# A change to a kernel

A Trainium2 kernel in raw Bass. Each change is traced through the code before it is run; then its result is given, and at the end why.

## The inputs

From the reference program:

~~~python
D_MODEL = 1024
BATCH = 1
SEQ = 256
DEPTH = 2
MEM_LEN = 256
EPS = 1e-6
SB_HEADS = 8
SB_HEAD_DIM = 64
SB_WIDTH = SB_HEADS * SB_HEAD_DIM
SB_BLOCK = 128
GLA_HEADS = 4
GLA_DK = 64
GLA_DV = 128
GLA_KW = GLA_HEADS * GLA_DK
GLA_VW = GLA_HEADS * GLA_DV
GLA_GATE_RANK = 16
GLA_GATE_TAU = 16.0
GLA_CHUNK = 64
CA_HEADS = 4
CA_HEAD_DIM = 128
CA_WIDTH = CA_HEADS * CA_HEAD_DIM
N_BRANCH = 3
IN_SPLITS = (SB_WIDTH, SB_WIDTH, SB_WIDTH, GLA_KW, GLA_KW, GLA_VW, GLA_GATE_RANK, GLA_VW, CA_WIDTH, N_BRANCH * D_MODEL)
IN_WIDTH = 3 * SB_WIDTH + 2 * GLA_KW + 2 * GLA_VW + GLA_GATE_RANK + CA_WIDTH + N_BRANCH * D_MODEL
D_FF = 2816
N_EXPERTS = 8
TOP_K = 2
D_FF_EXPERT = 3584
N_DENSE = (DEPTH + 1) // 2
N_MOE = DEPTH // 2
kernel_name = 'hybrid_sb_gla_memxattn_moe_trunk'
_drawn_inputs = setup_inputs
def setup_inputs(seed: int = 0) -> dict:
    key = jax.random.key(seed)
    ks = jax.random.split(key, 24)
    f32 = jnp.float32
    L = DEPTH
    def nrm(k, shape, fan_in):
        return jax.random.normal(k, shape, f32) * (fan_in ** -0.5)
    def gain(k, shape):
        return 1.0 + 0.1 * jax.random.normal(k, shape, f32)
    return {
        'x': jax.random.normal(ks[0], (BATCH, SEQ, D_MODEL), f32),
        'mem': jax.random.normal(ks[1], (BATCH, MEM_LEN, D_MODEL), f32),
        'mix_norm_g': gain(ks[2], (L, D_MODEL)),
        'w_in': nrm(ks[3], (L, D_MODEL, IN_WIDTH), D_MODEL),
        'sb_q_g': gain(ks[4], (L, SB_HEAD_DIM)),
        'sb_k_g': gain(ks[5], (L, SB_HEAD_DIM)),
        'gla_a_up': nrm(ks[6], (L, GLA_GATE_RANK, GLA_KW), GLA_GATE_RANK),
        'gla_a_b': 0.1 * jax.random.normal(ks[7], (L, GLA_KW), f32),
        'gla_o_g': gain(ks[8], (L, GLA_DV)),
        'ca_q_g': gain(ks[9], (L, CA_HEAD_DIM)),
        'ca_k_g': gain(ks[10], (L, CA_HEAD_DIM)),
        'mem_norm_g': gain(ks[11], (L, D_MODEL)),
        'w_mem_kv': nrm(ks[12], (L, D_MODEL, 2 * CA_WIDTH), D_MODEL),
        'w_br_sb': nrm(ks[13], (L, SB_WIDTH, D_MODEL), SB_WIDTH),
        'w_br_gla': nrm(ks[14], (L, GLA_VW, D_MODEL), GLA_VW),
        'w_br_ca': nrm(ks[15], (L, CA_WIDTH, D_MODEL), CA_WIDTH),
        'w_out': nrm(ks[16], (L, D_MODEL, D_MODEL), D_MODEL),
        'ffn_norm_g': gain(ks[17], (L, D_MODEL)),
        'ff_w_gate_up': nrm(ks[18], (N_DENSE, D_MODEL, 2 * D_FF), D_MODEL),
        'ff_w_down': nrm(ks[19], (N_DENSE, D_FF, D_MODEL), D_FF),
        'moe_w_router': nrm(ks[20], (N_MOE, D_MODEL, N_EXPERTS), D_MODEL),
        'moe_w_gate_up': nrm(ks[21], (N_MOE, N_EXPERTS, D_MODEL, 2 * D_FF_EXPERT), D_MODEL),
        'moe_w_down': nrm(ks[22], (N_MOE, N_EXPERTS, D_FF_EXPERT, D_MODEL), D_FF_EXPERT),
    }
def setup_inputs(seed=0):
    import zlib
    import numpy as np
    out = dict(_drawn_inputs(seed))
    spreads = {}
    factors = {'ca_q_g': 2.844}
    for name, (base, spread) in spreads.items():
        noise = np.random.default_rng([zlib.crc32(name.encode()), seed]).standard_normal(out[name].shape)
        drawn = base * np.exp(spread * noise) if base else spread * noise
        out[name] = __import__('jax').numpy.asarray(drawn.astype(out[name].dtype))
    for name, factor in factors.items():
        out[name] = (out[name] * factor).astype(out[name].dtype)
    return out
~~~

## The kernel

This version passes the check below. Parts that the changes do not touch are left out, as marked.

~~~python
from contextlib import ExitStack
import concourse.bass as bass
from concourse import mybir
F32 = mybir.dt.float32
F32R = mybir.dt.float32r
I32 = mybir.dt.int32
U32 = mybir.dt.uint32
ALU = mybir.AluOpType
ACT = mybir.ActivationFunctionType
AX = mybir.AxisListType
P = 128
SEQ, DM, MEM = 256, 1024, 256
NT = SEQ // P
KT = DM // P
LAYERS = 2
EPS = 1e-6
BW = 512
SB_HEADS, SB_DH = 8, 64
GLA_HEADS, GLA_DK, GLA_DV, GLA_CHUNK, GATE_RANK, GATE_TAU = 4, 64, 128, 64, 16, 16.0
CA_HEADS, CA_DH = 4, 128
BRANCHES = 3
D_FF, EXPERTS, D_EXP = 2816, 8, 3584
# ... lines 23 to 28 left out
RAW, SPLIT = 5, 5
# ... lines 30 to 34 left out
EXP_RAW, LOAD = 21, 3
# ... lines 36 to 39 left out
FF_BLOCKS = [(c, min(BW, D_FF - c)) for c in range(0, D_FF, BW)]
FF_PARTS = [FF_BLOCKS[:3], FF_BLOCKS[3:]]
FF_KT = 3 * BW // P
STEP = [(c, min(DM, D_EXP - c)) for c in range(0, D_EXP, DM)]
STEPS = len(STEP)
GU = [KT * 2 * w // EXP_SLAB for _, w in STEP]
DN = [w // P * DM // EXP_SLAB for _, w in STEP]
EXP_SLABS = sum(GU) + sum(DN)
SINGLE_SLOTS = 2
SINGLE = SINGLE_SLOTS * EXP_SLABS
END = EXP_SLABS - 2 * LOAD
HT = DM // P
LANE, LANES = 32, 4
PAIR, HALVES = 2 * LANE, 2
OUT = DM // LANES
HT_END = STEP[-1][1] // P
# ... lines 56 to 61 left out
def is_first(i):
    return type(i) is int and i == 0
WIDE_BLOCKS, FEW_BLOCKS = 3, 2
CAP, FEW = WIDE_BLOCKS * LANE, FEW_BLOCKS * LANE
BLOCKS_AT = (3, 2, 3, 2, 3, 3, 2)
# ... lines 67 to 70 left out
TURNS = 4
# ... lines 72 to 75 left out
        self.name, self.layer, self.kind, self.lhs = name, layer, kind, lhs
# ... lines 77 to 89 left out
    table = []
    def add(name, layer, kind, lhs, slabs, width, banks, taker):
        p = Product(name, layer, kind, lhs, slabs, width, banks, taker)
        p.first = sum(len(q.slabs) for q in table)
        p.end = p.first + len(slabs)
        p.before = [q for q in table if q.banks & banks][-3:]
        p.nth = sum(q.taker == taker for q in table) + 1
        table.append(p)
    pairs = [frozenset((0, 1)), frozenset((2, 3))]
    four = frozenset(range(4))
    turn = [0]
    def cols(name, layer, w, c, width, lhs, taker, pair=None):
# ... lines 102 to 135 left out
def trunk(nc, x_in, mem_in, mix_norm_g, w_in, sb_q_g, sb_k_g, gla_a_up, gla_a_b, gla_o_g, ca_q_g,
          ca_k_g, mem_norm_g, w_mem_kv, w_br_sb, w_br_gla, w_br_ca, w_out, ffn_norm_g, ff_gate_up,
          ff_down, moe_router, moe_slabs, out):
    table = product_table(w_in, w_mem_kv, (w_br_sb, w_br_gla, w_br_ca), w_out, ff_gate_up[0],
                          ff_down[0])
# ... lines 141 to 143 left out
    memory_in = mem_in[0].rearrange("(t p) d -> p t d", p=P)
    result = out[0].rearrange("(t p) d -> p t d", p=P)
    with ExitStack() as ctx:
        def sb(name, shape, dt=F32):
            return ctx.enter_context(nc.sbuf_tensor(name, shape, dt))
        def sem(name):
            return ctx.enter_context(nc.semaphore(name))
# ... lines 151 to 163 left out
        topu = sb("topu", [P, NT, EXPERTS], U32)
        route_w = sb("route_w", [P, KT, EXPERTS])
        route_g = sb("route_g", [P, KT])
        hn = sb("hn", [P, NT, DM])
        with ExitStack() as trunk_only:
# ... lines 169 to 188 left out
            xt0 = early("xt0", [P, 2, KT, SEQ], F32R)
# ... lines 190 to 196 left out
        yf = sb("yf", [P, 2, WIDE_BLOCKS * OUT], F32R)
        hs = sb("hs", [P, WIDE_BLOCKS * STEP[0][1] // LANES])
        xf = sb("xf", [P, WIDE_BLOCKS * OUT])
        hf = sb("hf", [P, 2, WIDE_BLOCKS * STEP[0][1] // LANES])
        sel = sb("sel", [P, NT, CAP])
        selT = sb("selT", [P, WIDE_BLOCKS, SEQ], F32R)
# ... lines 203 to 207 left out
        exp_slots = [exp_raw[:, n, :] for n in range(EXP_RAW)] + [exp_extra[:, :]]
# ... lines 209 to 236 left out
        def sm(a, *dims):
            n = 1
            for d in dims:
                n *= d
            v = small[:, a:a + n]
            return v if len(dims) == 1 else v.rearrange("p (a b) -> p a b", b=dims[1])
        E = EXPERTS
# ... lines 244 to 250 stand in the diff
        count, key, rank, cap, few = (sm(240 + 8 * i, E) for i in range(5))
        base = sm(288, OVER)
        pos, comb = sm(296, NT, E), sm(312, NT, E)
        ahead_of = sm(328, E, E)
        slot_pos, slot_comb = sm(400, NT, SLOTS + 1), sm(432, NT, SLOTS + 1)
        before, excess, start_at = sm(464, E), sm(472, E), sm(480, E)
        mk, mtmp = sm(496, SLOTS, E), sm(608, SLOTS, E)
        pos_now, row_no = small[:, 744:744 + NT], small[:, 748:748 + WIDE_BLOCKS]
        pair_row = small[:, 751:752]
        iota_e, rank_of_slot, order = sm(720, E), sm(728, E), sm(736, OVER)
        pa = ctx.enter_context(nc.psum_tensor("pa", [P, 4 * BW], F32))
        ps = ctx.enter_context(nc.psum_tensor("ps", [P, 4 * BW], F32))
        raw_ready = [sem(f"raw_ready{i}") for i in range(RAW)]
        hi_ready, lo_ready, slab_used = sem("hi_ready"), sem("lo_ready"), sem("slab_used")
        taken = {"act": sem("act_took"), "dve": sem("dve_took"), "rows": sem("tile_took")}
# ... lines 266 to 272 stand in the diff
        consts = sem("consts")
        norm_sq, norm_ms, norm_rs, norm_done = (sem(f"norm_{n}") for n in ("sq", "ms", "rs", "done"))
        turn_ready, turn_hi, turn_lo = sem("turn_ready"), sem("turn_hi"), sem("turn_lo")
        head_ms, head_rs, head_scaled, head_done = (sem(f"head_{n}") for n in (
            "ms", "rs", "scaled", "done"))
        sb_sp, sb_uu, sb_um, sb_min, sb_exp, sb_wm, sb_hi, sb_tri, sb_u_hi, sb_u_lo = (
            sem(f"sb_{n}") for n in ("softplus", "u", "u_masked", "arg", "weight", "weight_masked",
                                     "hi", "tri", "u_hi", "u_lo"))
        gla_lg, gla_la, gla_exp, gla_dec, gla_sc, gla_zero, gla_mask, gla_state, \
            gla_o, gla_scaled, gla_hi = (sem(f"gla_{n}") for n in (
                "lg", "la", "exp", "dec", "scores", "zero", "masked", "states", "o",
                "scaled", "hi"))
        ca_max, ca_exp, ca_scaled, ca_pt, ca_ptv, ca_hi = (sem(f"ca_{n}") for n in (
            "max", "exp", "scaled", "pT_act", "pT_dve", "hi"))
        branch_lo = sem("branch_lo")
        merge_step = sem("merge_step")
        ff_h, ff_hi, ff_lo = (sem(f"ff_{n}") for n in ("h", "hi", "lo"))
        act_step, dve_step, pool_step = sem("act_step"), sem("dve_step"), sem("pool_step")
        r_const, r_assign, r_gap, r_wd, r_table = (sem(f"route_{n}") for n in (
# ... lines 292 to 299 left out
        e_silu, e_h, e_turned, y_ready, scattered, added = (sem(n) for n in (
# ... lines 301 to 307 left out
        last_half_ready = sem("last_half_ready")
        def load_ready(i, j):
# ... lines 310 to 313 left out
            each = sum(n < END for n in range(j % EXP_RAW, EXP_SLABS, EXP_RAW))
            return i * (16 * each) + 16 * (known + j // EXP_RAW + 1 - each * len(BLOCKS_AT))
        def place(i, j):
            n = i * EXP_SLABS + j if type(i) is int else SINGLE
            return PLACES[(n + TURN) % FIRST_RAW if n < SINGLE else j % EXP_RAW]
        def wait_slab(pe, i, j):
            if type(i) is int and i * EXP_SLABS + j < SINGLE:
                n = i * EXP_SLABS + j
                pe.wait_ge(first_ready[n % FIRST_RAW], 16 * (n // FIRST_RAW + 1))
            elif j >= END and type(i) is not int:
                pe.wait_ge(end_ready[j - END], i * 16 + 16 * (1 - len(BLOCKS_AT)))
            elif j % LOAD == 0:
                pe.wait_ge(more_ready[j % EXP_RAW // LOAD], load_ready(i, j))
# ... lines 327 to 333 left out
        def banks_before(i):
            known = min(i, len(BLOCKS_AT)) if type(i) is int else len(BLOCKS_AT)
            return sum(len(token_banks(n, b)) for n, b in enumerate(BLOCKS_AT[:known])) + (i - known)
        def lanes_wide(s):
# ... lines 338 to 354 stand in the diff
            return a[g * LANE:(g + 1) * LANE]
        def raw_slot(j):
            return w_raw[:, j % RAW, :]
# ... lines 358 to 371 left out
        def in_order(side_work, product, alone):
            waiting = []
            def side():
                while waiting:
                    try:
                        next(waiting[0][1])
                        return
                    except StopIteration:
                        waiting.pop(0)
            def finish(name=None):
                while waiting and (name is None or any(n == name for n, _ in waiting)):
                    side()
            alone["start"]()
            for p in table:
                if p.name == "mem_k":
                    finish()
                    alone["x_norm"](p.layer)
                    waiting.insert(0, ("x_turn", alone["x_turn"](p.layer)))
                elif p.name == "sb_q":
                    finish("x_turn")
                elif p.name in ("branch0", "branch1", "branch2"):
                    finish({"branch0": "sb", "branch1": "gla", "branch2": "ca"}[p.name])
# ... lines 394 to 407 stand in the diff
        NORMED = ("mem_k", "sb_q", "sb_k", "ca_q")
        def split_slabs(p, splits_until, side, take, edge):
            for g, group in enumerate(p.groups):
# ... lines 411 to 472 left out
        def hidden_tile(p):
            c = [q for q in table if q.name == "ff_up"].index(p)
            part = [x for x in FF_PARTS if FF_BLOCKS[c] in x][0]
            return (FF_BLOCKS[c][0] - part[0][0]) // P
        @block.sync
        def _(sp):
# ... lines 479 to 525 left out
            def single_slabs(e, i, js):
                for j in js:
                    sp.wait_ge(slab_used, i * EXP_SLABS + (PRE + j + 1 - FIRST_RAW))
                    sp.dma_start(exp_slots[place(i, j)], moe_slabs[bass.ds(e, 1), j // LOAD, :, j % LOAD, :]
                                 .rearrange("e p n -> (e p) n"))\
                        .then_inc(first_ready[(i * EXP_SLABS + j) % FIRST_RAW], 16)
            def expert_slabs(e, i):
                end = EXP_SLABS if type(i) is int else END
                for j in range(0, end, LOAD):
                    sp.wait_ge(slab_used, i * EXP_SLABS + (PRE + j + LOAD - EXP_RAW))
                    n, at = j % EXP_RAW, place(i, j)
# ... lines 537 to 540 left out
                for j in range(end, EXP_SLABS):
                    sp.wait_ge(slab_used, i * EXP_SLABS + (PRE + j + 1 - EXP_RAW))
# ... lines 543 to 547 left out
                    sp.dma_start(dst[:, 0:DM], src[:, 0:DM]).then_inc(end_ready[j - END], 16)
                    sp.dma_start(dst[:, DM:], src[:, DM:]).then_inc(last_half_ready, 16)
            first = first_slabs()
# ... lines 551 to 556 stand in the diff
                    with nc.allow_non_contiguous_dma(reason="1024 numbers, once"):
                        sp.dma_start(route_g[:, :],
                                     ffn_norm_g[LAYERS - 1].rearrange("(k p) -> p k", p=P))\
# ... lines 560 to 562 left out
                if s >= RAW:
                    sp.wait_ge(lo_ready, s - RAW + 1)
                sp.dma_start(raw_columns(s), src).then_inc(raw_ready[s % RAW], 16)
# ... lines 566 to 586 left out
        def _(pool):
            steps = 0
            def link(ins):
                nonlocal steps
                steps += 1
                ins.then_inc(pool_step, 1)
                pool.wait_ge(pool_step, steps)
# ... lines 594 to 637 left out
            def inverse_root(rstd=nrstd):
                nonlocal norms
                for t in range(NT):
                    norms += 1
                    pool.wait_ge(norm_ms, norms)
# ... lines 643 to 651 stand in the diff
                    link(pool.memset(a_up[:, :, :], 0.0))
                    mixer_gains(0)
# ... lines 654 to 656 left out
            def x_turn(l):
                yield
                yield
                yield
# ... lines 661 to 668 stand in the diff
                    side()
                if p.name in NORMED:
# ... lines 671 to 742 left out
            def side_work(p):
                l = p.layer
                for name in side_names(p):
# ... lines 746 to 754 stand in the diff
            for g in range(2, LANES):
                link(pool.tensor_tensor(route_pick, route_pick, ident[:, g * LANE:g * LANE + E],
# ... lines 757 to 779 left out
        def _(act):
            steps = 0
            def link(ins):
                nonlocal steps
                steps += 1
                ins.then_inc(act_step, 1)
                act.wait_ge(act_step, steps)
# ... lines 787 to 814 left out
            def square(src, t, last=False):
                if last and t == 0:
                    act.wait_ge(turn_lo, turns)
# ... lines 818 to 824 left out
            def turned(dst, banks, t):
                nonlocal turns
                turns += 1
                act.wait_ge(turn_ready, turns)
                act.activation(dst[:, 0, :, t * P:(t + 1) * P],
                               banks[:, t * DM:(t + 1) * DM].rearrange("p (k t) -> p k t", k=KT),
                               ACT.Copy).then_inc(turn_hi, 1)
            def start():
                act.dma_start(mem_rows[:, :], mem_norm_g.rearrange("l (k p) -> (l k) p", p=P))\
                    .then_inc(mem_rows_loaded, 16)
                for s in range(FIRST_ACT):
                    act.dma_start(raw_columns(s), flat[s]).then_inc(raw_ready[s % RAW], 16)
                turned(xt0, ps, 0)
# ... lines 838 to 848 stand in the diff
                    act.wait_ge(x_loaded, 16)
                for t in range(NT):
                    if l > 0:
                        act.wait_ge(taken["rows"], residual("ff_down", l - 1, t))
# ... lines 853 to 860 left out
            def x_turn(l):
# ... lines 862 to 869 left out
            def ffn_norm(l):
                act.wait_ge(taken["rows"], residual("out", l, 1))
                square(xs[:, 1, :], 1)
            def route_left(t, turns):
                act.wait_ge(route_turned, turns)
                act.activation(route_x[:, t, LEFT_K, :], turned_half(t, LEFT), ACT.Copy)\
# ... lines 876 to 881 stand in the diff
                elif (p.name, at) == ("out", "tile0"):
                    act.wait_ge(taken["rows"], residual("out", p.layer, 0))
# ... lines 884 to 895 left out
            def product(p, side, finish):
# ... lines 897 to 920 left out
                if p.name == "gla_a":
                    at = min(p.banks) * BW
# ... lines 923 to 1062 left out
            def side_work(p):
                l = p.layer
                for name in side_names(p):
# ... lines 1066 to 1073 stand in the diff
                    .then_inc(route_copied, 1)
            route_copy(0)
            act.wait_ge(taken["rows"], residual("out", LAYERS - 1, 1))
# ... lines 1077 to 1081 left out
            def output(n, blocks):
                act.wait_ge(slab_used, n * EXP_SLABS + PRE)
                act.activation(yf[:, 0, 0:blocks * OUT], ps[:, 0:blocks * OUT], ACT.Copy)\
                    .then_inc(y_hi, 1)
            def expert(i, blocks, blocks_ago, blocks_next):
# ... lines 1087 to 1089 left out
                for s in range(STEPS):
                    used += GU[s]
# ... lines 1092 to 1098 stand in the diff
            act.wait_ge(r_table, 1)
            slots = act.value_load(slot_i[0:1, 0:1], min_val=EXPERTS, max_val=SLOTS)
            for i in range(1, len(BLOCKS_AT)):
# ... lines 1102 to 1104 left out
            act.wait_ge(slab_used, slots * EXP_SLABS + PRE)
# ... lines 1106 to 1109 left out
        def _(dve):
            steps = 0
            def link(ins):
                nonlocal steps
                steps += 1
                ins.then_inc(dve_step, 1)
                dve.wait_ge(dve_step, steps)
# ... lines 1117 to 1158 left out
            def turned(dst, banks, t):
                nonlocal turns
                turns += 1
                dve.wait_ge(turn_hi, turns)
                dve.tensor_tensor(
                    dst[:, 1, :, t * P:(t + 1) * P],
                    banks[:, t * DM:(t + 1) * DM].rearrange("p (k t) -> p k t", k=KT),
                    dst[:, 0, :, t * P:(t + 1) * P].bitcast(F32), ALU.subtract)\
                    .then_inc(turn_lo, 1)
                if banks is ps and t == NT - 1:
                    dve.wait_ge(turn_lo, turns)
                    dve.sem_inc(side_free, 1)
            def start():
                dve.wait_ge(mem_rows_turned, 1)
                dve.tensor_copy(mem_gain[:, :], gain_columns).then_inc(mem_gain_ready, 1)
                dve.wait_ge(mem_gain_ready, 1)
                turned(xt0, ps, 0)
# ... lines 1176 to 1186 stand in the diff
                    dve.wait_ge(x_loaded, 16)
                for t in range(NT):
                    mean_square(t)
                if l > 0:
                    dve.wait_ge(turn_ready, turns)
# ... lines 1192 to 1200 left out
            def x_turn(l):
# ... lines 1202 to 1209 left out
            def ffn_norm(l):
# ... lines 1211 to 1223 left out
            def route_scale(t, turns):
                nonlocal norms
                dve.wait_ge(norm_rs, norms + t + 1)
                dve.wait_ge(route_turned, turns)
                dve.tensor_scalar(hn[:, t, :], hn[:, t, :], nrstd[:, t:t + 1], None, ALU.mult)\
# ... lines 1229 to 1234 stand in the diff
                elif (p.name, at) == ("out", "tile0"):
                    for half in (LEFT, RIGHT):
                        route_gain(p.layer, 0, half)
# ... lines 1238 to 1241 left out
            def take(p, t):
# ... lines 1243 to 1246 left out
                elif not last_out(p):
                    dve.wait_ge(slab_used, p.end)
# ... lines 1249 to 1261 left out
                    dve.sem_inc(taken["rows"], 1)
# ... lines 1263 to 1290 left out
            def product(p, side, finish):
# ... lines 1292 to 1506 left out
            def side_work(p):
                l = p.layer
                for name in side_names(p):
# ... lines 1510 to 1517 stand in the diff
                link(dve.max(top[:, t, :], scores))
                link(dve.max_index(topu[:, t, :], top[:, t, :], scores))
            route_right(1, 3)
# ... lines 1521 to 1531 stand in the diff
            norms += NT
            dve.wait_ge(route_pos, 1)
# ... lines 1534 to 1541 left out
            def turn_tokens(i, blocks):
                for n, part in enumerate(token_banks(i, blocks)):
                    at, w = token_column(i, part[0]), len(part) * OUT
                    dve.wait_ge(gathered, banks_before(i) + (n + 1))
                    dve.transpose(xf[:, part[0] * OUT:part[0] * OUT + w], ps[:, at:at + w])\
                        .then_inc(x_ready, 1)
# ... lines 1548 to 1550 left out
            dve.tensor_tensor(wd, wd, nrstd[:, :], ALU.mult).then_inc(r_gap, 1)
            def slot_tables():
# ... lines 1553 to 1558 left out
                pairs = [P, E, E]
# ... lines 1560 to 1624 left out
            def add_slot(i):
                dve.wait_ge(scattered, i)
                for t in range(NT):
                    dve.scalar_tensor_tensor(out=xs_lane[:, t], in0=by_lane[:, :, t, :],
                                             scalar=slot_comb[:, t, column(i)],
                                             in1=xs_lane[:, t], op0=ALU.mult, op1=ALU.add)\
                        .then_inc(added, 1)
# ... lines 1632 to 1638 stand in the diff
                name_positions(i + 1)
                if not is_first(i):
# ... lines 1641 to 1646 left out
            def expert(i, blocks, blocks_ago, blocks_next):
# ... lines 1648 to 1650 left out
                for s in range(STEPS):
                    if s == 0 and is_first(i):
                        slot_tables()
# ... lines 1654 to 1661 stand in the diff
                    if s == 0:
                        if not is_first(i):
# ... lines 1664 to 1682 left out
        def _(pe):
# ... lines 1684 to 1691 left out
            def turn_tokens(normed, banks, t, first=False):
                nonlocal norms, turns
                if banks is ps and t == 0:
                    enter()
                if first:
                    pe.wait_ge(first_tile[t], 16)
                elif normed:
                    norms += 1
                    pe.wait_ge(norm_done, norms)
                src = start_x[t] if first else hn[:, t, :]
                for k in range(KT):
                    ins = pe.transpose(banks[:, t * DM + k * P:t * DM + (k + 1) * P],
                                       src[:, k * P:(k + 1) * P], ident[:, :])
                ins.then_inc(turn_ready, 1)
                turns += 1
# ... lines 1707 to 1710 left out
            def start():
# ... lines 1712 to 1714 left out
                pe.wait_ge(mem_rows_loaded, 16)
                pe.matmul(gain_columns, mem_rows[:, :], ident[0:LAYERS * KT, 0:LAYERS * KT],
# ... lines 1717 to 1728 stand in the diff
                yield
                yield
# ... lines 1731 to 1733 left out
            def ffn_norm(l):
                pass
            def turn_weighted(t):
# ... lines 1737 to 1744 left out
                ins.then_inc(turn_ready, 1)
# ... lines 1746 to 1767 left out
            def idle_passes(n, bank):
                for _ in range(n):
                    pe.matmul(pa[:, bank * BW:(bank + 1) * BW], xt0[:, 0, 0, 0:P],
                              xt0[:, 0, 0:2, :].rearrange("p k t -> p (k t)"), start=True, stop=True)
# ... lines 1772 to 1778 left out
            def product(p, side, finish):
                if p.name.startswith("branch"):
                    pe.wait_ge(branch_lo, BRANCHES * p.layer + int(p.name[-1]) + 1)
# ... lines 1782 to 1785 left out
                def ready(tiles):
# ... lines 1787 to 1790 left out
                    for q in p.before:
# ... lines 1792 to 1794 left out
                        elif both:
                            t = (max(both) - min(q.banks)) // 2
# ... lines 1797 to 1802 stand in the diff
                    if p.width < P:
                        for k in range(KT):
# ... lines 1805 to 1812 left out
                    for kk in range(per):
                        k = n * per + kk
                        for t in tiles:
                            hi, lo = (lhs[:, h, k, t * P:(t + 1) * P] for h in range(2))
                            for c in range(0, p.width, BW):
                                w = min(BW, p.width - c)
                                at = kk * p.width + c
# ... lines 1820 to 1826 left out
                def multiply_halves(group, t):
                    for c in range(2):
                        for i, n in enumerate(group):
                            s = p.first + n
                            hi, lo = (lhs[:, h, n, t * P:(t + 1) * P] for h in range(2))
                            at = slice(c * BW, (c + 1) * BW)
# ... lines 1833 to 1843 left out
                for g, group in enumerate(p.groups):
# ... lines 1845 to 1857 left out
                    for t in range(NT):
# ... lines 1859 to 1865 left out
                        for i, n in enumerate(group):
                            ins = multiply(n, [t])
                            last = n == group[-1]
# ... lines 1869 to 1900 left out
            def mm(dst, a, b, start, stop):
                return pe.matmul(dst, a, b, start=start, stop=stop, skip_group_check=True)
# ... lines 1903 to 1941 left out
            def gla_work(l):
# ... lines 1943 to 1995 left out
                for b in range(2):
                    for t in range(NT):
                        for h in range(2):
                            head, at = 2 * b + h, h * BW + (b * NT + t) * P
                            mm(ps[:, at:at + P], scT[:, h * 4 + b * NT + t, :],
                               gv[:, t, head * GLA_DV:(head + 1) * GLA_DV], b == 0 and t == 0, False)
                for b in range(2):
                    for c in range(1, 4):
                        for h in range(2):
                            r = slice(h * GLA_DK, (h + 1) * GLA_DK)
                            o = slice((c % 2) * GLA_CHUNK, (c % 2 + 1) * GLA_CHUNK)
                            at = h * BW + (b * NT + c // 2) * P
# ... lines 2008 to 2022 left out
            def ca_work(l):
# ... lines 2024 to 2026 left out
                for t in range(NT):
                    for h in range(CA_HEADS):
                        at = (t * CA_HEADS + h) * MEM
# ... lines 2030 to 2039 left out
                for m in range(NT):
                    for t in range(NT):
                        for h in range(CA_HEADS):
                            at = m * 2 * BW + h * SEQ + t * P
# ... lines 2044 to 2069 left out
            def side_work(p):
                l = p.layer
                for name in side_names(p):
# ... lines 2073 to 2080 stand in the diff
            route_parts(0, (0, KT))
            pe.wait_ge(route_act, 2)
            route_parts(1, (0, KT // 2))
# ... lines 2084 to 2093 left out
            mm(pa[:, BW:BW + NT * E], utri[:, :], assign.rearrange("p t e -> p (t e)"), True, False)
            mm(pa[:, BW + E:BW + 2 * E], ones[:, :], assign[:, 0, :], False, True)\
                .then_inc(route_pos, 1)
# ... lines 2097 to 2103 stand in the diff
                    at = token_column(n, b)
                    for t in range(NT):
                        if b == 0:
                            pe.wait_ge(sel_ready, n * NT + (t + 1))
                        for g in range(LANES):
                            ins = mm(lane(ps, g)[:, at:at + OUT],
                                     sel[:, t, b * LANE:(b + 1) * LANE],
                                     hn[:, t, g * OUT:(g + 1) * OUT],
                                     at % BW == 0 and t == 0, t == NT - 1)
                    if b in ends:
# ... lines 2114 to 2130 stand in the diff
                                ins = mm(ps[:, c:c + OUT],
                                         lane(selT, g)[:, b, t * P:(t + 1) * P],
# ... lines 2133 to 2154 left out
            def expert(i, blocks, blocks_ago, blocks_next):
                j = 0
                def gate_and_up(s, part):
# ... lines 2158 to 2161 left out
                    for q in part:
# ... lines 2163 to 2175 left out
                        ins.then_inc(slab_used, 1)
                        j += 1
                def down(s, part):
                    nonlocal j
# ... lines 2180 to 2208 stand in the diff
                    gather(1, blocks_next)
                else:
                    scatter_slot(i, blocks_ago)
                pe.wait_ge(e_h, i * STEPS + 1)
# ... lines 2213 to 2217 left out
                for s in range(2, STEPS):
# ... lines 2219 to 2221 left out
                    pe.wait_ge(e_h, i * STEPS + s)
# ... lines 2223 to 2241 left out
def expert_slabs_in_order(gate_up, down):
# ... lines 2243 to 2257 left out
    def rows_of_down(s):
        c, w = STEP[s]
        rows = down[:, c:c + w].reshape(EXPERTS, LANES, w // P, LANE, DM)
# ... lines 2261 to 2268 left out
def kernel(**inputs):
# ... lines 2270 to 2275 left out
    for name in _INS + ["moe_slabs"]:
# ... lines 2277 to 2282 left out
        args.append(nc.dram_tensor(f"in_{name}", a.shape, mybir.dt.from_np(a.dtype),
# ... lines 2284 to 2287 left out
~~~

## The check

Each version is built for the chip and then run in the instruction-level simulator with its race detector on. The run must end, and the outputs must be finite and agree with the reference within bounds. A version can fail by a data race, a semaphore race, a deadlock, NaN or inf, wrong values, a read of memory that it has not written, or a refusal by the build. The simulator fills memory that was never written with NaN and refuses most reads of bytes that still belong to an earlier tile.

## Change 1, to the kernel above

~~~diff
--- before.py
+++ after.py
@@ -244,7 +244,7 @@
         top = sm(16, NT, E)
         picks = small[:, 32:64].rearrange("p (c t e) -> p c t e", c=2, t=NT)
         pick1, pick2 = picks[:, 0], picks[:, 1]
-        assign, topi = sm(64, NT, E), sm(80, NT, E)
+        assign = sm(64, NT, E)
         w1, w2, wd = sm(104, NT), sm(106, NT), sm(108, NT)
         over, oidx, ozero = sm(112, E), sm(120, E), sm(128, E)
         slotf = sm(144, 1 + SLOTS)
@@ -266,7 +266,8 @@
         tile_done, left_done = sem("tile_done"), sem("left_done")
         side_ready, side_free = sem("side_ready"), sem("side_free")
         first_tile = [sem("mem_tile0_loaded"), sem("mem_tile1_loaded")]
-        mem_reloaded, mem_rows_loaded = sem("mem_reloaded"), sem("mem_rows_loaded")
+        mem_saved, mem_back = sem("mem_saved"), sem("mem_back")
+        mem_rows_loaded = sem("mem_rows_loaded")
         mem_rows_turned, mem_gain_ready = sem("mem_rows_turned"), sem("mem_gain_ready")
         x_loaded, gain_loaded, gains_loaded = (sem(n) for n in (
             "x_loaded", "gain_loaded", "gains_loaded"))
@@ -338,17 +339,19 @@
             return STEP[s][1] // LANES
         def hidden_chunks(s):
             return lanes_wide(s) // LANE
-        def gate_up(s, h, blocks):
+        def gate_up(s, h, blocks, pairs):
             w = lanes_wide(s)
             part = pa[:, 0:blocks * BW].rearrange("p (b c) -> p b c", c=BW)[:, :, h * w:(h + 1) * w]
-            if blocks == FEW_BLOCKS:
+            if pairs:
                 return part.rearrange("p b (k c) -> p b k c", c=LANE)
             return part
-        def hidden_rows(s, blocks):
+        def hidden_rows(s, blocks, pairs):
             w = lanes_wide(s)
-            if blocks == FEW_BLOCKS:
+            if pairs:
                 return hs[:, 0:blocks * w].rearrange("p (k b c) -> p b k c", b=blocks, c=LANE)
             return hs[:, 0:blocks * w].rearrange("p (b c) -> p b c", c=w)
+        def paired(i):
+            return not is_first(i)
         def half_rows(a, h):
             return a[h * PAIR:(h + 1) * PAIR]
         def lane(a, g):
@@ -394,14 +397,16 @@
                 elif after_norm(p):
                     finish()
                     alone["ffn_tokens"](p.layer)
-                elif p is last_down:
-                    waiting.append(("memory", alone["memory"](p.layer + 1)))
                 product(p, side, finish)
                 for name, work in side_work(p):
                     waiting.insert(0 if name == "head" else len(waiting), (name, work))
             finish()
         first_gate = [p for p in table if p.name == "ff_gate"][0]
         last_down = [p for p in table if p.name == "ff_down"][-1]
+        last_up = [p for p in table if p.name == "ff_up"][-1]
+        second_memory = [p for p in table if p.name == "mem_k"][1]
+        mem_turned = nc.dram_tensor("mem_turned", [P, 2 * KT * SEQ], F32R, kind="Internal").ap()
+        mem_parts = xt0[:, :, :, :].rearrange("p s k t -> p (s k t)")
         def side_names(p):
             return {"mem_k": ["head"], "sb_q": ["head"], "sb_k": ["head"], "ca_q": ["head"],
                     "sb_v": ["sb"], "gla_r": ["gla", "ca"], "ff_up": ["ff"]}.get(p.name, [])
@@ -551,6 +556,12 @@
             for s, src in enumerate(flat):
                 if s == FIRST_ACT + 2:
                     sp.dma_start(xs[:, :, :], tokens).then_inc(x_loaded, 16)
+                if s == 2 * RAW:
+                    sp.wait_ge(turn_lo, NT)
+                    sp.dma_start(mem_turned[:, :], mem_parts).then_inc(mem_saved, 16)
+                if s == last_down.first + RAW:
+                    sp.wait_ge(slab_used, last_up.end)
+                    sp.dma_start(mem_parts, mem_turned[:, :]).then_inc(mem_back, 16)
                 if s == 8 * RAW:
                     sp.dma_start(route_w[:, :, :], moe_router[0].rearrange("(k p) n -> p k n", p=P))\
                         .then_inc(route_loaded, 16)
@@ -643,9 +654,6 @@
                     pool.tensor_tensor(rstd[:, t:t + 1], nms[:, t:t + 1], half[:, 0:1], ALU.pow)\
                         .then_inc(norm_rs, 1)
                     pool.wait_ge(norm_rs, norms)
-            def memory(l):
-                yield
-                yield
             def x_norm(l):
                 inverse_root()
                 if l == 0:
@@ -661,8 +669,6 @@
             def ffn_norm(l):
                 inverse_root()
                 load_gain(2 * l + 2)
-                pool.wait_ge(turn_ready, NT * TURNS * (l + 1))
-                pool.dma_start(hn[:, :, :], memory_in).then_inc(mem_reloaded, 16)
                 mixer_gains(l + 1)
             def product(p, side, finish):
                 for _ in p.slabs:
@@ -746,9 +752,8 @@
                     yield name, (head_work() if name == "head" else sb_work(l) if name == "sb"
                                  else gla_work(l) if name == "gla" else ca_work(l) if name == "ca"
                                  else ff_work())
-            in_order(side_work, product, {"start": start, "memory": memory, "x_norm": x_norm,
-                                          "x_turn": x_turn, "ffn_tokens": ffn_norm})
-            pool.wait_ge(turn_ready, NT * (TURNS * LAYERS - 1))
+            in_order(side_work, product, {"start": start, "x_norm": x_norm, "x_turn": x_turn, "ffn_tokens": ffn_norm})
+            pool.wait_ge(turn_ready, NT * (TURNS * LAYERS - 2))
             pool.wait_ge(route_loaded, 32)
             link(pool.memset(route_pad[:, :, :], 0.0))
             link(pool.tensor_tensor(route_pick, ident[:, 0:E], ident[:, LANE:LANE + E], ALU.add))
@@ -838,11 +843,6 @@
                 splits_until(1)
                 turned(xt0, ps, 1)
                 splits_until(2)
-            def memory(l):
-                yield
-                for t in range(NT):
-                    turned(xt0, ps, t)
-                yield
             def x_norm(l):
                 if l == 0:
                     splits_until(3)
@@ -876,6 +876,8 @@
                     .then_inc(route_act, 1)
             def edge(p, at):
                 if (p.name, at) == ("branch2", "tile1"):
+                    if p.layer == 0:
+                        act.wait_ge(mem_saved, 16)
                     turned(xt0, ps, 0)
                 elif (p.name, at) == ("out", "first") or (p is first_gate and at == "first"):
                     turned(xt0, ps, 1)
@@ -1066,8 +1068,7 @@
                     yield name, (head_work() if name == "head" else sb_work(l) if name == "sb"
                                  else gla_work(l) if name == "gla" else ca_work(l) if name == "ca"
                                  else ff_work(p.width, hidden_tile(p)))
-            in_order(side_work, product, {"start": start, "memory": memory, "x_norm": x_norm,
-                                          "x_turn": x_turn, "ffn_tokens": ffn_norm})
+            in_order(side_work, product, {"start": start, "x_norm": x_norm, "x_turn": x_turn, "ffn_tokens": ffn_norm})
             def route_copy(t):
                 act.wait_ge(route_part, t + 1)
                 act.activation(route_s[:, t, :], pa[:, t * DM:t * DM + P], ACT.Copy)\
@@ -1092,7 +1093,8 @@
                     act.wait_ge(slab_used, used)
                     if s > 0 or not is_first(i):
                         act.wait_ge(e_turned, i * STEPS + s)
-                    act.activation(hidden_rows(s, blocks), gate_up(s, 0, blocks), ACT.Silu)\
+                    act.activation(hidden_rows(s, blocks, paired(i)), gate_up(s, 0, blocks, paired(i)),
+                                   ACT.Silu)\
                         .then_inc(e_silu, 1)
                     used += DN[s - 1] if s > 0 else 0
             expert(0, blocks_of(0), 0, blocks_of(1))
@@ -1176,11 +1178,6 @@
                 splits_until(1)
                 turned(xt0, ps, 1)
                 splits_until(2)
-            def memory(l):
-                yield
-                for t in range(NT):
-                    turned(xt0, ps, t)
-                yield
             def x_norm(l):
                 if l == 0:
                     splits_until(3)
@@ -1229,6 +1226,8 @@
                     .then_inc(norm_done, 1)
             def edge(p, at):
                 if (p.name, at) == ("branch2", "tile1"):
+                    if p.layer == 0:
+                        dve.wait_ge(mem_saved, 16)
                     turned(xt0, ps, 0)
                 elif (p.name, at) == ("out", "first") or (p is first_gate and at == "first"):
                     turned(xt0, ps, 1)
@@ -1510,8 +1509,7 @@
                     yield name, (head_work(p) if name == "head" else sb_work(l) if name == "sb"
                                  else gla_work(l) if name == "gla" else ca_work(l) if name == "ca"
                                  else ff_work(p.width, hidden_tile(p)))
-            in_order(side_work, product, {"start": start, "memory": memory, "x_norm": x_norm,
-                                          "x_turn": x_turn, "ffn_tokens": ffn_norm})
+            in_order(side_work, product, {"start": start, "x_norm": x_norm, "x_turn": x_turn, "ffn_tokens": ffn_norm})
             def strongest(t):
                 scores = pa[:, t * DM + P:t * DM + P + E]
                 dve.wait_ge(route_logit, t + 1)
@@ -1521,11 +1519,10 @@
             strongest(0)
             mean_square(1)
             strongest(1)
-            link(dve.tensor_copy(topi, topu[:, :, :]))
             dve.wait_ge(r_const, 1)
             both = [P, 2, NT, E]
             link(dve.tensor_tensor(picks, iota_e.unsqueeze(1).unsqueeze(1).broadcast_to(both),
-                                   topi[:, :, 0:2].rearrange("p t c -> p c t").unsqueeze(3)
+                                   topu[:, :, 0:2].rearrange("p t c -> p c t").unsqueeze(3)
                                    .broadcast_to(both), ALU.is_equal))
             dve.tensor_tensor(assign, pick1, pick2, ALU.add).then_inc(r_assign, 1)
             route_scale(1, 3)
@@ -1632,7 +1629,7 @@
             def choose(i, blocks):
                 dve.wait_ge(selt_turned, i + 1)
                 rows = [row_no[:, b:b + 1] for b in range(blocks)]
-                for b, row in enumerate([pair_row] if blocks == FEW_BLOCKS else rows):
+                for b, row in enumerate([pair_row] + rows[2:] if paired(i) else rows):
                     ins = dve.tensor_scalar(selT[:, b, :], ps[:, DM:DM + SEQ], row, None,
                                             ALU.is_equal)
                 ins.then_inc(selt_ready, 1)
@@ -1654,8 +1651,8 @@
                     used += GU[s]
                     dve.wait_ge(slab_used, used)
                     dve.wait_ge(e_silu, i * STEPS + (s + 1))
-                    dve.tensor_tensor(hidden_rows(s, blocks), gate_up(s, 1, blocks),
-                                      hidden_rows(s, blocks), ALU.mult).then_inc(e_h, 1)
+                    dve.tensor_tensor(hidden_rows(s, blocks, paired(i)), gate_up(s, 1, blocks, paired(i)),
+                                      hidden_rows(s, blocks, paired(i)), ALU.mult).then_inc(e_h, 1)
                     dve.wait_ge(e_h, i * STEPS + (s + 1))
                     n = blocks * lanes_wide(s)
                     dve.transpose(hf[:, s % 2, 0:n], hs[:, 0:n]).then_inc(e_turned, 1)
@@ -1717,12 +1714,6 @@
                           start=True, stop=True).then_inc(mem_rows_turned, 1)
                 turn_tokens(False, ps, 1, True)
                 idle_turns(5, 0)
-            def memory(l):
-                yield
-                pe.wait_ge(mem_reloaded, 16)
-                for t in range(NT):
-                    turn_tokens(False, ps, t)
-                yield
             def x_norm(l):
                 pass
             def x_turn(l):
@@ -1797,6 +1788,8 @@
                             pe.wait_ge(taken["rows"], NT * (q.nth - 1) + t + 1)
                     if p.lhs in ("xt0", "xt1"):
                         pe.wait_ge(turn_lo, turns)
+                    if p is second_memory:
+                        pe.wait_ge(mem_back, 16)
                 def multiply(n, tiles):
                     s = p.first + n
                     pe.wait_ge(lo_ready, s + 1)
@@ -2073,8 +2066,7 @@
                     yield name, (head_work() if name == "head" else sb_work(l) if name == "sb"
                                  else gla_work(l) if name == "gla" else ca_work(l) if name == "ca"
                                  else ff_work(p.width))
-            in_order(side_work, product, {"start": start, "memory": memory, "x_norm": x_norm,
-                                          "x_turn": x_turn, "ffn_tokens": ffn_norm})
+            in_order(side_work, product, {"start": start, "x_norm": x_norm, "x_turn": x_turn, "ffn_tokens": ffn_norm})
             pe.wait_ge(route_folded, 1)
             pe.wait_ge(route_act, 1)
             pe.wait_ge(route_dve, 1)
@@ -2097,7 +2089,6 @@
             mm(pa[:, 3 * BW:3 * BW + E], ones[:, :], assign[:, 0, :], True, False)
             mm(pa[:, 3 * BW:3 * BW + E], ones[:, :], assign[:, 1, :], False, True)\
                 .then_inc(route_count, 1)
-            idle_passes(1, 2)
             def gather(n, blocks):
                 ends = [part[-1] for part in token_banks(n, blocks)]
                 for b in range(blocks):
@@ -2114,17 +2105,23 @@
                         ins.then_inc(gathered, 1)
             gather(0, blocks_of(0))
             def scatter_slot(n, blocks):
+                pairs = paired(n - 1)
                 pe.wait_ge(selt_ready, n)
                 pe.wait_ge(y_ready, n)
                 for t in range(NT):
-                    for part in range(2 if blocks == FEW_BLOCKS else 0):
+                    for part in range(2 if pairs else 0):
                         for g in (0, 2, 1, 3):
                             c, n = g * BW + t * OUT, g % 2 * OUT
                             ins = mm(ps[:, c:c + OUT],
                                      half_rows(selT, g // 2)[:, 0, t * P:(t + 1) * P],
                                      half_rows(yf, g // 2)[:, part, n:n + OUT],
-                                     part == 0 and t == 0, part == 1)
-                    for b in range(0 if blocks == FEW_BLOCKS else blocks):
+                                     part == 0 and t == 0, part == 1 and blocks == 2)
+                    for part in range(2 if pairs and blocks > 2 else 0):
+                        for g in range(LANES):
+                            c = g * BW + t * OUT
+                            ins = mm(ps[:, c:c + OUT], lane(selT, g)[:, 1, t * P:(t + 1) * P],
+                                     lane(yf, g)[:, part, BW:BW + OUT], False, part == 1)
+                    for b in range(0 if pairs else blocks):
                         for part in range(2):
                             for g in range(LANES):
                                 c = g * BW + t * OUT
@@ -2180,29 +2177,40 @@
                     pe.wait_ge(e_turned, i * STEPS + (s + 1))
                     chunks = hidden_chunks(s)
                     n = EXP_SLAB // DM
-                    for q in part:
-                        wait_slab(pe, i, j)
-                        for kk in range(n):
-                            k = q * n + kk
-                            if kk == 1 and j == EXP_SLABS - 1 and type(i) is not int:
-                                pe.wait_ge(last_half_ready, i * 16 + 16 * (1 - len(BLOCKS_AT)))
-                            for h in range(HALVES if blocks == FEW_BLOCKS else 0):
-                                c = kk * DM + h * BW
-                                ins = mm(half_rows(ps, h)[:, 0:BW],
-                                         hf[:, s % 2, k * PAIR:(k + 1) * PAIR],
-                                         exp_slots[place(i, j)][:, c:c + BW], s == 0 and k == 0,
-                                         s == STEPS - 1 and k == HT_END - 1)
-                            for b in range(0 if blocks == FEW_BLOCKS else blocks):
-                                for g in range(LANES):
-                                    c = kk * DM + g * OUT
-                                    ins = mm(lane(ps, g)[:, b * OUT:(b + 1) * OUT],
-                                             hf[:, s % 2, (b * chunks + k) * LANE:
-                                                (b * chunks + k + 1) * LANE],
-                                             exp_slots[place(i, j)][:, c:c + OUT],
-                                             s == 0 and k == 0 and b * OUT % BW == 0,
-                                             s == STEPS - 1 and k == HT_END - 1)
-                        ins.then_inc(slab_used, 1)
-                        j += 1
+                    first, last = s == 0, s == STEPS - 1
+                    each = 2 if paired(i) else 1
+                    for qs in (part[a:a + each] for a in range(0, len(part), each)):
+                        for m, q in enumerate(qs):
+                            if not paired(i):
+                                break
+                            wait_slab(pe, i, j + m)
+                            for kk in range(n):
+                                k = q * n + kk
+                                for h in range(HALVES):
+                                    c, at = kk * DM + h * BW, k * blocks * LANE
+                                    ins = mm(half_rows(ps, h)[:, 0:BW], hf[:, s % 2, at:at + PAIR],
+                                             exp_slots[place(i, j + m)][:, c:c + BW],
+                                             first and k == 0, last and k == HT_END - 1)
+                            if blocks == FEW_BLOCKS:
+                                ins.then_inc(slab_used, 1)
+                        for m, q in enumerate(qs):
+                            if not paired(i):
+                                wait_slab(pe, i, j + m)
+                            elif blocks == FEW_BLOCKS:
+                                break
+                            for kk in range(n):
+                                k = q * n + kk
+                                for b in range(2 if paired(i) else 0, blocks):
+                                    at = (k * blocks + b if paired(i) else b * chunks + k) * LANE
+                                    for g in range(LANES):
+                                        c = kk * DM + g * OUT
+                                        ins = mm(lane(ps, g)[:, b * OUT:(b + 1) * OUT],
+                                                 hf[:, s % 2, at:at + LANE],
+                                                 exp_slots[place(i, j + m)][:, c:c + OUT],
+                                                 first and k == 0 and b * OUT % BW == 0,
+                                                 last and k == HT_END - 1)
+                            ins.then_inc(slab_used, 1)
+                        j += len(qs)
                 gate_and_up(0, range(GU[0]))
                 if is_first(i):
                     turn_choice(i)
~~~

### Trace

1. Hunks in order.
 - `topi` dropped from `small`.
 - `mem_reloaded` replaced by `mem_saved`, `mem_back`.
 - `gate_up`, `hidden_rows` take `pairs`; `paired(i)` is true for every slot but 0.
 - `in_order`: the "memory" work is dropped; DRAM `mem_turned` [128, 4096] and `mem_parts` over `xt0` added.
 - sync: a save of `xt0` at s = 10, a load of it at `last_down.first + 5`.
 - pool, act, dve, pe: `memory` removed; the pool wait is now `NT * (TURNS * LAYERS - 2)`.
 - act, dve: `mem_saved` waited at layer 0 "branch2"/"tile1".
 - act, dve: new layout for `hs`; dve: `topu` read in place of `topi`; `choose` writes `pair_row` plus `rows[2:]` into `selT`.
 - pe: `mem_back` wait in `ready`; `idle_passes(1, 2)` removed; `scatter_slot` and `down` rewritten over `selT`, `yf`, `hf`, `ps`, `exp_slots`, `slab_used`.

2. Save. `sp.wait_ge(turn_lo, NT)` waits for 2. `start` runs `turned(xt0, ps, 0)` and `turned(xt0, ps, 1)`, each one `turn_lo`. The DVE waits `turn_hi` before its subtract, so at 2 both ScalarE's high half and the DVE's low half are in. Both sides of the DMA are F32R, so there is no cast, and 2*8*256 = 4096 elements match. Could `xt0` be overwritten while being saved? The next printed writer is `edge` at "branch2"/"tile1", where act and dve both run `wait_ge(mem_saved, 16)`. Closed by those lines.

3. Load back. `sp.wait_ge(slab_used, last_up.end)` comes before the DMA into `xt0`, so the gate and up products have finished reading. Can the wait deadlock? It stands before slab `last_down.first + 5`; every slab through `last_down.first + 4` is already issued, so last_up's slabs do not need anything behind the wait. No cycle. The DRAM read follows the DRAM write because act waited `mem_saved` before the turns whose products lead to `last_up.end`. The reader is `second_memory`, with `pe.wait_ge(mem_back, 16)` in `ready`. Layer 1's write of `xt0` at branch2 follows that product through `turn_ready`. Some idle work reads `xt0` in `idle_passes`; its other calls are left out.

4. Turn counts. Earlier there were TURNS = 4 groups per layer, the last (route) one outside this count: 2*(8-1) = 14. One group (layer 1's memory) is gone: 2*(8-2) = 12. Act, dve and pe count `turns` locally and each loses two, and the `side_free` increment in dve's `turned` goes together with pe's `enter()` call. The pool's old `mem_reloaded` and its only printed wait go together. Consistent.

5. `topu` operand. `max_index` is linked on `dve_step`, so the value is complete before `is_equal` reads it. VectorE converts integer streams to fp32, exact for values 0 to 7. The view `p t c -> p c t` with a broadcast is the one `topi` had. No fault shown.

6. Hidden layout for a 3-block paired slot. `p (k b c)` with b = 3 puts block b of chunk k at column (3k+b)*32; after the 32x32 transpose `hf` has the same order. `down` reads `at = k * blocks * LANE`, width 64, for blocks 0 and 1, and `(k * blocks + b) * LANE` for b = 2. k = 0: 0..63 and 64..95; k = 1: 96..159 and 160..191. For slot 0, `b * chunks + k` matches `(b c)`. For 2 blocks, k*64 as before. Correct.

7. PSUM flags in `down`. Pairs write bank 0, partitions 64h to 64h+63, start only at k = 0. Block 2 writes 512..767 in bank 1 with `b * OUT % BW == 0` true at k = 0. Each bank × quadrant is cleared once, and the two regions are in different banks, so the interleaving of two slabs does not clear a partial sum.

8. `slab_used` in `down`. With 2 blocks the first inner loop increments per slab and the second breaks. With 3 the first does not and the second increments per slab. Slot 0 breaks the first at once. One per slab in every case; `j += len(qs)` covers an odd tail. Holding two slabs before a release is well inside 21 slots.

9. Scatter. `pairs = paired(n - 1)` is taken before the inner `n = g % 2 * OUT`. For n = 1, slot 0, it is False; later True. `choose(i)` with `paired(i)` fills `selT[:, 0]` with pair_row and `selT[:, 1]` with rows[2], and the scatter reads `lane(selT, g)[:, 1]` with `yf` 512..767, block 2's columns. Start is at part 0, t 0 only; t = 1 and block 2 use False. The half tile g//2 has 64 rows and row tile g has 32, so the two differ in tiling mode and are not different row tiles of one tiling mode in bank g. Values agree.

10. Waits that went with the old `down`. The removed text held `if kk == 1 and j == EXP_SLABS - 1 and type(i) is not int:` followed by `pe.wait_ge(last_half_ready, i * 16 + 16 * (1 - len(BLOCKS_AT)))`. The new text has only `wait_slab(pe, i, j + m)`. Is the second half of the last slab still covered? On sync, unchanged: `sp.dma_start(dst[:, 0:DM], src[:, 0:DM]).then_inc(end_ready[j - END], 16)` and `sp.dma_start(dst[:, DM:], src[:, DM:]).then_inc(last_half_ready, 16)`. For a run-time i and j >= END, `wait_slab` waits `end_ready[j - END]` alone, which counts the first-half DMA. Lines 543 to 547 are left out, but the removed condition names this very slab.

11. Does that path run? `slots` has `min_val=EXPERTS` = 8 and `BLOCKS_AT` has 7 entries, so slot 7 is handled with a run-time i at the least. There i = 7 gives a target of 7*16 + 16*(1-7) = 16 for both semaphores. In step 3 of that slot, the last `qs` reaches slab EXP_SLABS - 1; kk = 0 reads columns 0..1023, kk = 1 reads `c = DM + h * BW`, that is 1024..2047. Nothing else printed makes PE wait for the second DMA. `slab_used` runs from PE to SP, so it orders only the earlier readers before the DMA.

12. Could the first DMA's completion imply the second's? It was issued earlier, and the Trainium skill's DMA page says that even for two DMAs through one engine only the completion semaphore of a DMA shows its data landed. The order here is even the wrong way round: the awaited DMA is the earlier one. So the PE read of columns 1024..2047 and the DMA write of them are unordered, on every schedule.

13. Weighing. Memory save and restore, layouts, flags and counts close. What stays open is the dropped `last_half_ready` wait, at the last slab of every run-time slot, slot 7 included. The race detector should report an unordered SBUF write and read; stale weights would be only its consequence. The forecast is a data race on `exp_slots`.

Verdict before the run: it fails with a data race (chance of passing: 4 in 100).

### Result

The version was refused by the build.

~~~text
ValueError: only gpsimd can initiate dmas that cast (dtypes that differ, or float32r to float32r), but attempted to cast in_=AP(tensor=SBTensorHandle(name='xt0', shape=VecI64([128, 2, 8, 256]), dtype=dt.float32r, base_partition=0, manual_sbuf_range=None, manual_base_name=None, donated_from=None), offset=0, ap=[[4096, 128], [1, 4096]], const_val=None, runtime_checks=(), dep_tracking_offset=None) to out=AP(tensor=DRamTensorHandle(name='mem_turned', shape=VecI64([128, 4096]), dtype=dt.float32r, base_partition=0, manual_sbuf_range=None, manual_base_name=None, donated_from=None), offset=0, ap=[[4096, 128], [1, 4096]], const_val=None, runtime_checks=(), dep_tracking_offset=None)
  line 2294, in kernel: trunk(nc, *args, out)
  line 482, in trunk: @block.sync
  line 561, in _: sp.dma_start(mem_turned[:, :], mem_parts).then_inc(mem_saved, 16)
~~~

## Trying a fix

The message names `in_`, the [128, 2, 8, 256] `xt0` viewed as 4096 elements per partition, and `out`, the [128, 4096] `mem_turned`. Both are float32r, and `sp.dma_start(mem_turned[:, :], mem_parts)` issues the copy from sync. Equal dtypes do not avoid the cast: the Trainium skill's DMA page says a float32r destination always casts, and casting belongs to GpSimd. The added F32R declaration of `mem_turned` set this off. The restore into `mem_parts` has the same slip. A float32 DRAM copy with a float32 source view cures the save; the restore moves to GpSimd so that `xt0` is still written as float32r for its matmuls. Steps 10 to 12 also establish a separate fault hidden by the refusal: `down` dropped `last_half_ready`. Its wait is restored.

~~~diff
--- before.py
+++ after.py
@@ -406,5 +406,5 @@
         last_up = [p for p in table if p.name == "ff_up"][-1]
         second_memory = [p for p in table if p.name == "mem_k"][1]
-        mem_turned = nc.dram_tensor("mem_turned", [P, 2 * KT * SEQ], F32R, kind="Internal").ap()
+        mem_turned = nc.dram_tensor("mem_turned", [P, 2 * KT * SEQ], F32, kind="Internal").ap()
         mem_parts = xt0[:, :, :, :].rearrange("p s k t -> p (s k t)")
         def side_names(p):
@@ -559,8 +559,5 @@
                 if s == 2 * RAW:
                     sp.wait_ge(turn_lo, NT)
-                    sp.dma_start(mem_turned[:, :], mem_parts).then_inc(mem_saved, 16)
-                if s == last_down.first + RAW:
-                    sp.wait_ge(slab_used, last_up.end)
-                    sp.dma_start(mem_parts, mem_turned[:, :]).then_inc(mem_back, 16)
+                    sp.dma_start(mem_turned[:, :], mem_parts.bitcast(F32)).then_inc(mem_saved, 16)
                 if s == 8 * RAW:
                     sp.dma_start(route_w[:, :, :], moe_router[0].rearrange("(k p) n -> p k n", p=P))\
@@ -656,4 +653,7 @@
                     pool.wait_ge(norm_rs, norms)
             def x_norm(l):
+                if l > 0:
+                    pool.wait_ge(slab_used, last_up.end)
+                    pool.dma_start(mem_parts, mem_turned[:, :]).then_inc(mem_back, 16)
                 inverse_root()
                 if l == 0:
@@ -2187,4 +2187,6 @@
                             for kk in range(n):
                                 k = q * n + kk
+                                if kk == 1 and j + m == EXP_SLABS - 1 and type(i) is not int:
+                                    pe.wait_ge(last_half_ready, i * 16 + 16 * (1 - len(BLOCKS_AT)))
                                 for h in range(HALVES):
                                     c, at = kk * DM + h * BW, k * blocks * LANE
~~~

The save is float32 on both sides, and the casting restore comes from GpSimd after `last_up.end`, before its layer 1 norm work, so neither copy meets the refusal. `mem_back` still rises once by 16 and guards `second_memory`. Restored values are already rounded, so casting should keep them. The half-slab wait has its old target. Risks are left-out idle reads of `xt0` and the cast's handling in the build; a pass is somewhat more likely than not. Chance of passing: 66 in 100.

The patched version passed the check.

The run confirms that the float32 save, the GpSimd restore and the added wait together pass the check (the patched version was not run on a chip). The cast fault is cured. What is given up is the restore's place in the sync queue at `last_down.first + RAW`: it now waits behind GpSimd's earlier work. Float32 views on both sides in sync would also avoid the cast. No run tested the `last_half_ready` hunk alone, so its need is not proven by a run.

## Why change 1 failed

The rule that decides is the one in the message, and the Trainium skill's DMA page gives it too: a float32r destination makes a DMA a cast, whatever the source, and a cast may be issued only from GpSimd. Before the change no DMA moved the turned memory tiles: `memory_in` was loaded again and `turned` wrote `xt0` from ScalarE and VectorE, to which the DMA rule does not apply.

On a chip. The build refuses this version, so no program exists and nothing reaches a chip.

The trace in hindsight. Step 2 went wrong: "Both sides of the DMA are F32R, so there is no cast". It assumed that equal dtypes mean no cast, and never tested float32r on a sync-issued DMA. Step 3 passed the load back without the same test, and step 13's "Memory save and restore ... close" repeats the error.

Steps 10 to 12 found a second fault: PE no longer waits for `last_half_ready` at the last slab of a run-time slot. The patched version puts that wait back. The race itself was not run, since the refusal came first, so step 13's forecast and the verdict of a data race named the wrong failure.

Step 4's counts (14, 12) agree with the changed wait; its account of why rests partly on omitted lines.

To carry over. When a change adds a DMA from the sync or scalar queue that touches a float32r tensor, check both sides' dtypes against the cast rule: dtypes that differ count as a cast, and so does a float32r destination even from a float32r source, so issue the casting DMA from GpSimd, or, as for the save of `xt0` here, view both sides as float32.
